# A change to a kernel

A Trainium2 kernel in raw Bass. Each change is traced through the code before it is run; then its result is given, and at the end why.

## The inputs

From the reference program:

~~~python
D_MODEL = 1024
BATCH = 1
SEQ = 256
DEPTH = 1
CTX_LEN = 256
GRID_W = 64
NORM_EPS = 1e-6
SGU_WIDTH = 1024
SGU_GROUPS = 8
SGU_GROUP_DIM = SGU_WIDTH // SGU_GROUPS
CHUNK = 128
TINY_DIM = 64
ATTN_BLOCK = 128
ROPE_BASE = 10000.0
NA_HEADS = 16
NA_HEAD_DIM = 32
NA_WIDTH = NA_HEADS * NA_HEAD_DIM
NA_ROWS = 8
NA_COLS = 16
N_EXPERTS = 64
TOP_K = 8
EXPERT_FF = 256
SHARED_FF = 256
ROUTE_SCALE = 2.5
EXPERT_BLOCK = 128
COL_U = 0
COL_V = COL_U + SGU_WIDTH
COL_TQ = COL_V + SGU_WIDTH
COL_TK = COL_TQ + TINY_DIM
COL_TV = COL_TK + TINY_DIM
COL_NQ = COL_TV + TINY_DIM
COL_NK = COL_NQ + NA_WIDTH
COL_NV = COL_NK + NA_WIDTH
COL_GA = COL_NV + NA_WIDTH
COL_GB = COL_GA + D_MODEL
IN_WIDTH = COL_GB + D_MODEL
DEPTH_2 = 2
HEAD_DIM = 64
SB_HEADS = 8
MOBA_HEADS = 8
SB_WIDTH = SB_HEADS * HEAD_DIM
MOBA_WIDTH = MOBA_HEADS * HEAD_DIM
SB_Q_BLOCK = 128
MOBA_BLOCK = 256
MOBA_TOPK = 3
MOBA_Q_CHUNK = 128
ROPE_THETA = 500000.0
ROPE_DIM = HEAD_DIM // 4
LN_EPS = 1e-5
def setup_inputs(seed=0):
    out = dict(first_inputs(seed))
    for name, value in second_inputs(seed + 1).items():
        if name != "x":
            out[name + "_2"] = value
    return out
def setup_inputs(seed=0):
    import zlib
    import numpy as np
    out = dict(_drawn_inputs(seed))
    spreads = {}
    factors = {'b_in': 4.1, 'sgu_ln_b': 8.0, 'na_rpb': 21.678}
    for name, (base, spread) in spreads.items():
        noise = np.random.default_rng([zlib.crc32(name.encode()), seed]).standard_normal(out[name].shape)
        drawn = base * np.exp(spread * noise) if base else spread * noise
        out[name] = __import__('jax').numpy.asarray(drawn.astype(out[name].dtype))
    for name, factor in factors.items():
        out[name] = (out[name] * factor).astype(out[name].dtype)
    return out
~~~

## The kernel

This version passes the check below. Parts that the changes do not touch are left out, as marked.

~~~python
from contextlib import ExitStack
import numpy as np
import concourse.bass as bass
from concourse import mybir
ALU = mybir.AluOpType
ACT = mybir.ActivationFunctionType
AX_X = mybir.AxisListType.X
F32 = mybir.dt.float32
U32 = mybir.dt.uint32
I32 = mybir.dt.int32
P = 128
D = 1024
S = 256
TT = S // P
KT = D // P
CTX = 256
GRID_W = 64
ROWS = S // GRID_W
NORM_EPS = 1e-6
LN_EPS = 1e-5
GROUPS = 8
TINY = 64
NH, NDH = 16, 32
NW = NH * NDH
NA_ROWS, NA_COLS = 8, 16
E = 64
TOP_K = 8
FF = 256
ROUTE_SCALE = 2.5
CAP = 80
XB = 4
ROUND = 3
COL_U, COL_V, COL_TQ = 0, D, 2 * D
COL_NQ = COL_TQ + 3 * TINY
COL_NK, COL_NV = COL_NQ + NW, COL_NQ + 2 * NW
COL_GA = COL_NQ + 3 * NW
COL_GB = COL_GA + D
L2 = 2
H2, DH2 = 8, 64
W2 = H2 * DH2
ROPE2 = DH2 // 4
DFF = 2816
FT = DFF // P
ALPHA = (2 * L2) ** 0.25
CHUNK = 512
MASKED = -1e30
SLOTS = 9
SLOT = 2048
ARENA = 30464
DR = 6
CONST = {}
_at = 0
for _name, _n in [("ident", P), ("ones", P), ("past01", P), ("future", P), ("own_future", P),
                  ("window", GRID_W), ("zeros", S), ("tcos", TT * 32), ("tsin", TT * 32),
                  ("pcos", TT * 8), ("psin", TT * 8), ("earlier", P), ("slot", CAP), ("expert", E), ("token", TT)]:
    CONST[_name] = (_at, _n)
    _at += _n
N_CONST = _at
def constants():
    c = np.zeros((P, N_CONST), np.float32)
    def put(name, value):
        at, n = CONST[name]
        c[:, at:at + n] = np.asarray(value, np.float32).reshape(P, n)
    q, k = np.arange(P)[:, None], np.arange(P)[None, :]
    put("ident", q == k)
    put("ones", np.ones((P, P)))
    put("past01", k < q)
    put("future", np.where(k <= q, 0.0, MASKED))
    put("own_future", np.where(k < q, 0.0, MASKED))
    cq, ck = (np.arange(P) % GRID_W)[:, None], np.arange(GRID_W)[None, :]
    start = np.clip(cq - NA_COLS // 2, 0, GRID_W - NA_COLS)
    put("window", np.where((ck >= start) & (ck < start + NA_COLS), 0.0, MASKED))
    put("earlier", q < k)
    put("slot", np.broadcast_to(np.arange(1, CAP + 1), (P, CAP)))
# ... lines 75 to 89 left out
    def __init__(self, slots):
        self.slots = list(slots)
        self.at = 0
        self.count = {s: 0 for s in self.slots}
        self.place = {}
        self.owner = {s: None for s in self.slots}
        self.before = {}
        self.in_loop = None
        self.iterations = {}
    def take(self, key):
        s = self.slots[self.at % len(self.slots)]
        assert key not in self.place, key
        self.place[key] = (s, self.count[s], 0)
        self.before[key] = [self.owner[s]] if self.owner[s] is not None else []
        self.owner[s] = key
        self.count[s] += 1
        self.at += 1
        if self.in_loop is not None:
            self.in_loop[1].append(key)
    def loop(self):
        self.in_loop = (self.at, [], dict(self.count), dict(self.owner))
# ... lines 111 to 123 left out
HEAD = [2 * j + side for side in range(P // DH2) for j in range(H2 * DH2 // P)]
ITEMS = [(t, h, CHUNK // (P * (t + 1)), P * (t + 1))
         for t in range(TT) for h in range(0, H2, CHUNK // (P * (t + 1)))]
NI = len(ITEMS)
LAST_OF_TILE = [max(i for i, it in enumerate(ITEMS) if it[0] == t) for t in range(TT)]
NA_STEPS = TT * NH
def plan():
    main, long, hold = Ring([0, 1, 2]), Ring([3, 4, 5, 6]), Ring([7])
    units = Ring(range(SLOTS))
    freed_by, sources, order = {}, {}, []
    def unit(key, job, *source):
        units.take(key)
        freed_by[key] = job
        sources[key] = source
        order.append(key)
    def chunk(key, job, *source):
        for half in range(2):
            unit(key + (half,), job, "rows", *source, half)
# ... lines 142 to 213 left out
    for t in range(TT):
        main.take(("rk", t))
    main.take(("cnt", 0))
    for i in range(2):
        hold.take(("ix", i))
# ... lines 219 to 226 left out
    def expert_step(which, down_which, turn):
        if which is not None:
            unit(("eg", which), ("gu", which), "expert", "w_e_gate")
            unit(("eu", which), ("gu", which), "expert", "w_e_up")
            main.take(("gu", which))
        if turn is not None:
            for half in range(2):
                main.take(("gT", turn, half))
        if down_which is not None:
            unit(("ed", down_which), ("yd", down_which, 1), "expert", "w_e_down")
            for n in range(2):
                long.take(("yd", down_which, n))
# ... lines 239 to 293 left out
        for t in range(TT):
            long.take(("fd", n, t))
    for pair in range(FT // 2 + 1):
        if pair < FT // 2:
            unit(("fg", pair), ("fg", 2 * pair + 1), "ff", "w_ffn_gate_2", pair * FF)
            unit(("fu", pair), ("fg", 2 * pair + 1), "ff", "w_ffn_up_2", pair * FF)
            for f in (2 * pair, 2 * pair + 1):
                main.take(("fg", f))
        if pair:
            d = pair - 1
            after = ("fg", 2 * (d + 2)) if d + 2 < FT // 2 else ("fd", 0, 0) if d + 2 == FT // 2 else ("fd", 1, 1)
            unit(("fd", d), after, "down", "w_ffn_down_2", d * FF)
    for r in (main, long, hold, units):
        r.end_loop(L2)
    banks = {**main.place, **long.place, **hold.place}
    return banks, units, freed_by, sources, order
FILL_NAMES = [("qm", 0), ("km", 0), ("vm", 0), ("gs", 0), ("gs", 1), ("gm", 0), ("gm", 1)]
FILLERS = [(name, n, t) for name, n in FILL_NAMES for t in range(TT)]
LAYER_KEYS = ("l_in", "bs", "bm", "l_wo", "fg", "fu", "fd")
DVE_STEPS_PER_LAYER = 104
def build(nc, a):
    banks, units, freed_by, sources, order = plan()
    ctx = ExitStack()
    with ctx:
        def sb(name, *dims, dt=F32):
            return ctx.enter_context(nc.sbuf_tensor(name, [P, *dims], dt))
        sems = {}
        def sem(name):
            if name not in sems:
                sems[name] = ctx.enter_context(nc.semaphore(name))
            return sems[name]
        psum = [ctx.enter_context(nc.psum_tensor(f"bank{b}", [P, CHUNK], F32)) for b in range(8)]
        bank_full = [sem(f"bank_full{b}") for b in range(8)]
        bank_free = [sem(f"bank_free{b}") for b in range(8)]
        landed = [sem(f"weights_landed{s}") for s in range(SLOTS)]
        ring = sb("weight_ring", SLOTS, SLOT)
        const = sb("const", N_CONST)
        x = sb("x", TT, D)
        cols = sb("cols", 440)
        arena = sb("arena", ARENA)
        token_of = sb("token_of", E + 1, dt=U32)
        token_now = sb("token_now", ROUND, dt=U32)
        row_of = sb("row_of", TT * TOP_K, dt=U32)
        top_e = sb("top_e", TT * TOP_K, dt=U32)
        counts = sb("counts", E + 1, dt=I32)
        def k(name, *dims):
            at, n = CONST[name]
            v = const[:, at:at + n]
            return v
        class Columns:
            def __init__(self):
                self.at = 0
            def take(self, n):
                self.at += n
                assert self.at <= 440
                return cols[:, self.at - n:self.at]
        cc = Columns()
        c_col = cc.take(2 * KT)
        sc_col = cc.take(2 * KT)
        ada_b = cc.take(48)
        mod = cc.take(96)
        gain = cc.take(2 * KT)
        mixA = cc.take(2 * KT)
        in_b = cc.take(8)
        bs = cc.take(GROUPS)
        small = cc.take(64)
        cols_na = cc.take(NA_STEPS), cc.take(NA_STEPS)
        mbn, mbs = cc.take(TT * H2), cc.take(TT * H2)
        w_of, pos_of, row_f = (cc.take(TT * TOP_K) for _ in range(3))
        lnm, lnv = cc.take(2 * TT), cc.take(2 * TT)
        def area(at, *dims):
            n = int(np.prod(dims))
            assert at + n <= ARENA
            v = arena[:, at:at + n]
            if len(dims) == 2:
                return v.rearrange("p (a b) -> p a b", b=dims[1])
            if len(dims) == 3:
                return v.rearrange("p (a b c) -> p a b c", b=dims[1], c=dims[2])
            return v
        posb = area(0, NH, DR, GRID_W)
        ga, gb, mg = area(0, TT, D), area(2048, TT, D), area(4096, TT, D)
        hT = area(6144, KT, 2 * S)
        oaT, mT = area(6144, KT, S), area(8192, KT, S)
        xn, cn = area(10240, TT, D), area(12288, TT, D)
        v_, u_ = xn, cn
        nqT, nkT, nv = area(14336, 4, S), area(15360, 4, 2 * S), area(17408, 4, NW)
        rows = area(14336, 4, D)
        pr, prT = area(19456, 2, CHUNK), area(20480, 2, CHUNK)
        junk = area(19456, 2048)
# ... lines 383 to 396 left out
        rt_b = area(7680, E)
        score, biased, rep_, wt = (area(7744 + 128 * i, TT, E) for i in range(4))
        top = area(8256, TT, 8)
        pos = area(8272, TT, E)
        over = area(8400, TT, E)
# ... lines 402 to 412 left out
        gates = area(10240, 2, TT, D)
        o = area(14336, 2, TT, W2)
        oT = area(16384, 2, 4 * S)
        lmg, lmT = area(18432, TT, D), area(20480, KT, S)
        ln = area(22528, 4, D)
        es, rw, wT_ = area(26624, 2, CHUNK), area(27648, 2, CHUNK), area(28672, 2, CHUNK)
        rope = area(29696, 4, 128)
        fh = area(2048, FT, S)
        silu = area(26624, 2, S)
        def bank(key):
            return psum[banks[key][0]]
        def wait_bank(eng, key, it=0):
            b, n, per = banks[key]
            if n or per:
                eng.wait_ge(bank_free[b], n + it * per)
        def wait_full(eng, key, it=0):
            b, n, per = banks[key]
            eng.wait_ge(bank_full[b], n + 1 + it * per)
        def wait_out(eng, key, it=0):
            b, n, per = banks[key]
            eng.wait_ge(bank_free[b], n + 1 + it * per)
        def full(ins, key):
            ins.then_inc(bank_full[banks[key][0]], 1)
        def out(ins, key):
            ins.then_inc(bank_free[banks[key][0]], 1)
        def wait_around(eng, first, key, it):
            wait_out(eng, first)
            b, n, per = banks[key]
            assert n + 1 > per
            eng.wait_ge(bank_free[b], n + 1 - per + it * per)
        def wait_weights(eng, key, it=0):
            s, n, per = units.place[key]
            eng.wait_ge(landed[s], 16 * (n + 1 + it * per))
        def w(key, rows_, cols_):
            s = units.place[key][0]
            return ring[:, s, 0:rows_ * cols_].rearrange("p (k n) -> p k n", n=cols_)
        pieces = [(COL_TQ, 3 * TINY, ("tiny", 3)), (COL_NV, CHUNK, ("nv", 3))]
        for name, col in (("v", COL_V), ("u", COL_U), ("ga", COL_GA), ("gb", COL_GB)):
            for n in range(2):
                pieces.append((col + n * CHUNK, CHUNK, (name, n, 1)))
        piece_of = {p[2][:-1]: i for i, p in enumerate(pieces)}
        def wait_piece(eng, i):
            eng.wait_ge(sem(f"bias_landed{i % 2}"), 16 * (i // 2 + 1))
        block = ctx.enter_context(nc.Block())
        def overflow(eng, body):
            eng.wait_ge(sem("counts_ready"), 1)
            most = eng.value_load(counts[0:1, E:E + 1], min_val=0, max_val=S)
            with eng.If(most > CAP):
                done = eng.alloc_register(f"over_done_{eng.engine.name}")
                eng.reg_mov(done, 0)
                with eng.Fori(0, E) as e:
                    n = eng.value_load(counts[0:1, bass.ds(e, 1)], min_val=0, max_val=S)
                    with eng.If(n > CAP):
                        body(e, eng.snap(done, min_val=0, max_val=E - 1))
                        eng.reg_add(done, done, 1)
        @block.sync
        def _(sp):
            def load(key, it=0):
                s = units.place[key][0]
                for before in units.before[key]:
                    back = before[0] == "previous iteration"
                    job = freed_by[before[1] if back else before]
                    at = (it - 1) if back else it
                    if not back and units.iterations.get(before) != units.iterations.get(key):
                        at = units.iterations.get(before, 1) - 1
                    b, n, per = banks[job]
                    if back:
                        assert n + 1 > per, (key, job)
                    sp.wait_ge(bank_full[b], n + 1 + at * per)
                    if not isinstance(at, int):
                        sp.sem_inc(sem("slots_freed"), 1)
                kind, *src = sources[key]
                if kind == "rows":
                    name, col, half = src
                    m = a[name][it] if name.endswith("_2") else a[name]
                    dst = w(key, 4, CHUNK)
                    view = m[half * CHUNK:(half + 1) * CHUNK, col:col + CHUNK]
                elif kind == "half":
                    name, col = src
                    m = a[name][it] if name.endswith("_2") else a[name]
                    dst, view = w(key, 4, CHUNK), m[:, col:col + CHUNK]
                elif kind == "tiny":
                    dst, view = w(key, KT, 3 * TINY), a["w_in"][:, COL_TQ:COL_NQ]
                elif kind == "ff":
                    name, col = src
                    m = a[name][it] if name.endswith("_2") else a[name]
                    dst, view = w(key, KT, FF), m[:, col:col + FF]
                elif kind == "down":
                    name, row = src
                    m = a[name][it] if name.endswith("_2") else a[name]
                    dst, view = w(key, 2, D), m[row:row + FF, :]
                else:
                    which = key[1]
                    e = it if it is not None else 0
                    if which == "last":
                        e = E - 1
                    elif which == "first":
                        e = 0
                    else:
                        e = it * ROUND + which + (0 if src[0] == "w_e_down" else 1)
                    view = a[src[0]][e].rearrange("(p k) n -> p k n", p=P)
                    dst = w(key, 2, D) if src[0] == "w_e_down" else w(key, KT, FF)
                    sp.dma_start(dst, view).then_inc(landed[s], 16)
                    return
                sp.dma_start(dst, view.rearrange("(k p) n -> p k n", p=P)).then_inc(landed[s], 16)
            def is_expert(key):
                return key[0] in ("eg", "eu", "ed")
            sp.dma_start(x[:, :, :], a["x"].rearrange("(t p) d -> p t d", p=P)).then_inc(sem("x_landed"), 16)
            sp.dma_start(cn, a["ctx"].rearrange("(t p) d -> p t d", p=P)).then_inc(sem("ctx_landed"), 16)
            for key in order:
                if key[0] not in LAYER_KEYS and (not is_expert(key) or key[1] == "first"):
                    load(key)
            with sp.Fori(0, (E - 1) // ROUND) as it:
                for key in order:
                    if is_expert(key) and key[1] in range(ROUND):
                        load(key, it)
            load(("ed", "last"))
            def loads(e, done):
                sp.wait_ge(sem("over_tensor"), 6 * done + 1)
                for j, (name, rows_, cols_) in enumerate((("w_e_gate", KT, FF), ("w_e_up", KT, FF), ("w_e_down", 2, D))):
                    sp.dma_start(ring[:, j, :].rearrange("p (k n) -> p k n", n=cols_),
                                 a[name][e].rearrange("(k p) n -> p k n", p=P)).then_inc(sem("over_landed"), 16)
            overflow(sp, loads)
            with sp.Fori(0, L2) as layer:
                for key in order:
                    if key[0] in LAYER_KEYS:
                        load(key, layer)
            sp.wait_ge(sem("x_new"), TT + 2 * TT * L2)
            sp.dma_start(a["out"].rearrange("(t p) d -> p t d", p=P), x[:, :, :]).then_inc(sem("stored"), 16)
            sp.wait_ge(sem("stored"), 16)
        @block.gpsimd
        def _(pool):
            def bcast(name, at, n):
                return bass.AP(tensor=a[name].tensor, offset=at, ap=[[0, P], [1, n]])
            s = sem("small_landed")
            pool.dma_start(c_col, a["c_cols"]).then_inc(s, 16)
            pool.dma_start(ada_b, a["b_ada_cols"]).then_inc(s, 16)
            pool.dma_start(gain, a["gains"]).then_inc(s, 16)
            pool.dma_start(in_b, a["b_in_cols"]).then_inc(s, 16)
            pool.dma_start(bs, a["b_s_cols"]).then_inc(s, 16)
            pool.dma_start(const[:, :], a["consts"]).then_inc(s, 16)
            for i, (col, n, _) in enumerate(pieces[:2]):
                pool.dma_start(bias[:, i, 0:n], bcast("b_in", col, n)).then_inc(sem(f"bias_landed{i}"), 16)
            width = 2 * NA_COLS - 1
            table = NH * (2 * NA_ROWS - 1) * width
            pool.dma_start(a["rpb_copies"], bass.AP(tensor=a["na_rpb"].tensor, offset=0, ap=[[0, GRID_W], [1, table]]))\
                .then_inc(sem("copies_stored"), 16)
            pool.wait_ge(sem("copies_stored"), 16)
            for half in range(2):
                first = NA_ROWS - 1 - (TT - 1) * 2 - half
                for r in range(DR):
                    pool.dma_start(
                        posb[half * GRID_W:(half + 1) * GRID_W, :, r, :],
                        bass.AP(tensor=a["rpb_copies"].tensor, offset=(first + r) * width + NA_COLS - 1,
                                ap=[[table - 1, GRID_W], [(2 * NA_ROWS - 1) * width, NH], [1, GRID_W]]),
                    ).then_inc(sem("posb_landed"), 16)
            pool.dma_start(ln_g, bcast("sgu_ln_g", 0, D)).then_inc(sem("sgu_landed"), 16)
            pool.dma_start(ln_b, bcast("sgu_ln_b", 0, D)).then_inc(sem("sgu_landed"), 16)
            pool.dma_start(wsT, a["w_sT"]).then_inc(sem("sgu_landed"), 16)
            pool.dma_start(w_tiny[0:TINY, :], a["tiny_w_o"]).then_inc(sem("sgu_landed"), 16)
            pool.wait_ge(s, 16 * 6)
            pool.wait_ge(sem("posb_landed"), 16 * 2 * DR)
            flat = posb.rearrange("p h r c -> p (h r) c")
            nc.gpsimd.tensor_tensor(flat, flat, k("window").unsqueeze(1).to_broadcast([P, NH * DR, GRID_W]),
                                    ALU.add).then_inc(sem("posb_ready"), 1)
            for i, (col, n, _) in enumerate(pieces):
                if i >= 2:
# ... lines 580 to 587 left out
            def gather(e, slot):
                nc.gpsimd.tensor_copy(token_now[0:CAP, slot:slot + 1], token_of[0:CAP, bass.ds(e, 1)])\
                    .then_inc(sem("token_now_ready"), 1)
                pool.wait_ge(sem("token_now_ready"), e + 1)
                pool.sem_inc(sem("gathers_begun"), 1)
                nc.gpsimd.indirect_dma_start(
                    out=xg[0:CAP, slot, :], out_offset=None, in_=a["h2_rows"],
                    in_offset=bass.IndirectOffsetOnAxis(ap=token_now[0:CAP, slot:slot + 1], axis=0),
                ).then_inc(sem(f"gathered{slot}"), 16)
            pool.wait_ge(sem("h2_stored"), 16)
# ... lines 598 to 612 left out
            for i in range(TT * TOP_K):
                if i >= 4:
                    pool.wait_ge(sem("row_added"), i - 3)
                nc.gpsimd.indirect_dma_start(
                    out=back[:, i % 4, :], out_offset=None, in_=a["expert_rows"].rearrange("e c d -> (e c) d"),
                    in_offset=bass.IndirectOffsetOnAxis(ap=row_of[:, i:i + 1], axis=0),
                ).then_inc(sem(f"returned{i % 4}"), 16)
            with pool.Fori(0, L2) as layer:
                pool.wait_ge(sem("x_new"), TT + 2 * TT * layer)
                for j, name in enumerate(("ln_mix_g_2", "ln_mix_b_2", "ln_ffn_g_2", "ln_ffn_b_2")):
                    row = a[name][layer]
                    pool.dma_start(ln[:, j, :], row.partition_broadcast(P)).then_inc(sem("ln_landed"), 16)
        def wait_weights_of_item(eng, i, it):
            if i < NI:
                eng.wait_ge(sem("stick_weights"), NI * it + i + 1)
            else:
                wait_out(eng, ("sc", i), it)
        @block.tensor
        def _(pe):
            mm = nc.tensor.matmul
            def turn(dst, src, m=P):
                return nc.tensor.transpose(dst, src, k("ident")[0:m, 0:m])
            def turns(key, pieces_, it=0):
                wait_bank(pe, key, it)
                for j, src in enumerate(pieces_):
                    last = turn(bank(key)[0:src.shape[1], j * P:(j + 1) * P], src)
                full(last, key)
            def turn_tiles(key, src, g, it=0):
                turns(key, [src[:, t, (2 * g + j) * P:(2 * g + j + 1) * P] for j in range(2) for t in range(TT)], it)
            def token_major(key, left, t, units_, kts, it=0, cols_=CHUNK, done=True):
                wait_bank(pe, key, it)
                n = 0
                for uk in units_:
                    wait_weights(pe, uk, it)
                    wv = w(uk, kts, cols_)
                    for j in range(kts):
                        last = mm(bank(key)[:, 0:cols_], left[:, n, t * P:(t + 1) * P], wv[:, j, :],
                                  start=(n == 0), stop=(n == kts * len(units_) - 1))
                        n += 1
                full(last, key)
            def feature_major(key, right, tokens, units_, fts, it=0):
                wait_bank(pe, key, it)
                for s_, f in enumerate(fts):
                    for n in range(KT):
                        uk = units_[n // 4]
                        if s_ == 0 and n % 4 == 0:
                            wait_weights(pe, uk, it)
                        last = mm(bank(key)[:, s_ * tokens:(s_ + 1) * tokens],
                                  w(uk, 4, CHUNK)[:, n % 4, f * P:(f + 1) * P], right[:, n, 0:tokens],
                                  start=(n == 0), stop=(n == KT - 1))
                full(last, key)
            def both(key):
                return [key + (0,), key + (1,)]
            def modulation(job, chunks):
                wait_bank(pe, job)
                for i, n in enumerate(chunks):
                    for u in both(("ada", n)):
                        wait_weights(pe, u)
                    for f in range(4):
                        for kt in range(KT):
                            at = 2 * (4 * i + f)
                            last = mm(bank(job)[:, at:at + 2], w(("ada", n, kt // 4), 4, CHUNK)[:, kt % 4, f * P:(f + 1) * P],
                                      sc_col[:, 2 * kt:2 * kt + 2], start=(kt == 0), stop=(kt == KT - 1))
                full(last, job)
# ... lines 677 to 804 left out
            def gate_up(key, right, gk, uk, f, f_in_unit, it=0):
                wait_bank(pe, key, it)
                for j, unit_key in enumerate((gk, uk)):
                    wait_weights(pe, unit_key, it)
                    for kt in range(KT):
                        last = mm(bank(key)[:, j * S:(j + 1) * S], w(unit_key, KT, FF)[:, kt, f_in_unit * P:(f_in_unit + 1) * P],
                                  right[:, kt, :], start=(kt == 0), stop=(kt == KT - 1))
                full(last, key)
            pe.wait_ge(sem("chosen"), TT)
            for t in range(TT):
# ... lines 815 to 818 left out
                full(last, ("rk", t))
            wait_bank(pe, ("cnt", 0))
            for t in range(TT):
                last = mm(bank(("cnt", 0))[:, 0:E], k("ones"), rep_[:, t, :], start=(t == 0), stop=(t == TT - 1))
            full(last, ("cnt", 0))
            for i, batches in enumerate((range(1), range(1, E // XB))):
                wait_bank(pe, ("ix", i))
# ... lines 826 to 849 left out
            def turn_rows(which, slot, it=0):
                for half in range(2):
                    key = ("gT", which, half)
                    wait_bank(pe, key, it)
                    for j in range(4):
                        src = xg[0:CAP, slot, :].rearrange("c (p k) -> c k p", k=KT)[:, 4 * half + j, :]
                        last = turn(bank(key)[:, j * CAP:(j + 1) * CAP], src, CAP)
                    full(last, key)
            def expert_hidden(which, slot, it=0):
                key = ("gu", which)
                wait_bank(pe, key, it)
                for j, u in enumerate(("eg", "eu")):
                    wait_weights(pe, (u, which), it)
                    wv = w((u, which), KT, FF).rearrange("p k (m f) -> p k f m", f=2)
                    for f in range(2):
                        at = (2 * j + f) * CAP
                        for kt in range(KT):
                            last = mm(bank(key)[:, at:at + CAP], wv[:, kt, f, :], xgT[:, slot, kt * CAP:(kt + 1) * CAP],
                                      start=(kt == 0), stop=(kt == KT - 1))
                full(last, key)
            def expert_down(which, slot, it=0):
                wait_weights(pe, ("ed", which), it)
                for n in range(2):
                    key = ("yd", which, n)
                    wait_bank(pe, key, it)
                    for f in range(2):
                        last = mm(bank(key)[0:CAP, :], hid[:, slot, f * CAP:(f + 1) * CAP],
                                  w(("ed", which), 2, D)[:, f, n * CHUNK:(n + 1) * CHUNK], start=(f == 0), stop=(f == 1))
                    full(last, key)
            pe.wait_ge(sem("gathered0"), 16)
            turn_rows("first", 0)
            for half in range(2):
                wait_out(pe, ("gT", "first", half))
            expert_hidden("first", 0)
            pe.wait_ge(sem("gathered1"), 16)
            turn_rows("second", 1)
            with pe.Fori(0, (E - 1) // ROUND) as it:
                for j in range(ROUND):
                    for half in range(2):
                        if j:
                            wait_out(pe, ("gT", j - 1, half), it)
                        else:
                            wait_around(pe, ("gT", "second", half), ("gT", ROUND - 1, half), it)
                    expert_hidden(j, (j + 1) % ROUND, it)
                    s_ = (j + 2) % ROUND
                    pe.wait_ge(sem(f"gathered{s_}"), 16 * (it + (2 if s_ < 2 else 1)))
                    turn_rows(j, s_, it)
                    if j:
                        wait_out(pe, ("gu", j - 1), it)
                    else:
                        wait_around(pe, ("gu", "first"), ("gu", ROUND - 1), it)
                    expert_down(j, j, it)
            wait_out(pe, ("gu", ROUND - 1), (E - 1) // ROUND - 1)
            expert_down("last", 0)
            def products(e, done):
                pe.wait_ge(sem("over_landed"), 48 * (done + 1))
                pe.wait_ge(sem("over_vector"), 6 * done + 1)
                for f in range(2):
                    for j in range(2):
                        wv = ring[:, j, :].rearrange("p (k n) -> p k n", n=FF)
                        for kt in range(KT):
                            last = mm(psum[f][:, j * S:(j + 1) * S], wv[:, kt, f * P:(f + 1) * P], h2T[:, kt, :],
                                      start=(kt == 0), stop=(kt == KT - 1))
                    last.then_inc(sem("over_tensor"), 1)
                pe.wait_ge(sem("over_vector"), 6 * done + 3)
                wv = ring[:, 2, :].rearrange("p (k n) -> p k n", n=D)
                for n in range(2):
                    for t in range(TT):
                        for f in range(2):
                            last = mm(psum[2 + 2 * n + t][:, :], ffs[:, f, t * P:(t + 1) * P],
                                      wv[:, f, n * CHUNK:(n + 1) * CHUNK], start=(f == 0), stop=(f == 1))
                        last.then_inc(sem("over_tensor"), 1)
            for n in range(2):
                wait_out(pe, ("yd", "last", n))
            pe.sem_inc(sem("over_tensor"), 1)
            overflow(pe, products)
            with pe.Fori(0, L2) as layer:
                pe.wait_ge(sem("x_new"), TT + 2 * TT * layer)
                for g in range(4):
                    turn_tiles(("l_xT", g), x, g, layer)
                for g in range(4):
                    wait_out(pe, ("l_xT", g), layer)
                for name in ("qs", "ks"):
                    for p in range(2):
                        feature_major((name, p), xT, S, both(("l_in", name)), (2 * p, 2 * p + 1), layer)
                for t in range(TT):
                    token_major(("vs", t), xT, t, both(("l_in", "vs")), 4, layer)
                for name in ("qs", "ks", "vs"):
                    for p in range(2):
                        wait_out(pe, (name, p), layer)
                for i in range(2 * NI + 2):
                    if i < 2 * NI:
                        b = i // NI
                        if i == NI:
                            for name in ("qmT", "kmT"):
                                for p in range(2):
                                    wait_out(pe, (name, p), layer)
                            for t in range(TT):
                                wait_out(pe, ("vm", 0, t), layer)
                        t, h0, nh, keys = ITEMS[i % NI]
# ... lines 950 to 1029 left out
        def _(act):
            A = nc.scalar.activation
# ... lines 1032 to 1101 left out
            def silus(job, it=0):
                for f in range(2):
                    wait_full(act, (job, f), it)
                    A(act_ff[:, f, :], bank((job, f))[:, 0:S], ACT.Silu).then_inc(sem("silu_done"), 1)
# ... lines 1106 to 1108 left out
            def rows_out(which, slot, it=0):
                wait_full(act, ("gT", which, 0), it)
                out(A(xgT[:, slot, 0:4 * CAP], bank(("gT", which, 0))[:, 0:4 * CAP], ACT.Copy), ("gT", which, 0))
            def silu_of(which, slot, it=0):
                wait_full(act, ("gu", which), it)
                A(sil[:, slot, :], bank(("gu", which))[:, 0:2 * CAP], ACT.Silu).then_inc(sem("sil_done"), 1)
            def output(which, slot, it, row):
                act.wait_ge(sem(f"rows_stored{slot}"), 16 * (it + 1))
                wait_full(act, ("yd", which, 0), it)
                out(A(ys[0:CAP, slot, 0:CHUNK], bank(("yd", which, 0))[0:CAP, :], ACT.Copy), ("yd", which, 0))
                for n in range(2):
                    wait_out(act, ("yd", which, n), it)
                act.dma_start(a["expert_rows"][row], ys[0:CAP, slot, :]).then_inc(sem(f"rows_stored{slot}"), 16)
            for s_ in range(ROUND):
                act.sem_inc(sem(f"rows_stored{s_}"), 16)
            rows_out("first", 0)
            silu_of("first", 0)
# ... lines 1126 to 1131 left out
            output("last", 0, (E - 1) // ROUND, E - 1)
            def silus_over(e, done):
                for f in range(2):
                    act.wait_ge(sem("over_tensor"), 6 * done + 2 + f)
                    A(act_ff[:, f, :], psum[f][:, 0:S], ACT.Silu).then_inc(sem("over_scalar"), 1)
            overflow(act, silus_over)
            act.wait_ge(sem("sums3"), 1)
            A(small[:, 34:36], small[:, 32:34], ACT.Sqrt).then_inc(sem("roots3"), 1)
# ... lines 1140 to 1204 left out
        def _(dve):
            V = nc.vector
            own = sem("vector_step")
            count = [0, 0, 0]
            def step(ins, it=0):
                ins.then_inc(own, 1)
                count[0] += 1
                return ins
            def settle(it=None):
                dve.wait_ge(own, count[0] if it is None else count[0] + it * count[2])
            def rms(src, at, slot):
                for t in range(TT):
                    step(V.tensor_tensor_reduce(junk[:, 0:D], src[:, t, :], src[:, t, :], 1.0 / D, NORM_EPS,
                                                ALU.mult, ALU.add, small[:, at + t:at + t + 1]))
                    settle()
# ... lines 1220 to 1235 left out
            def add_bias(key, f0, nf):
                out(V.tensor_tensor(m3[:, f0:f0 + nf, :], bank(key)[:, 0:2 * nf].rearrange("p (f w) -> p f w", w=2),
                                    ada_b[:, f0:f0 + nf].unsqueeze(2).to_broadcast([P, nf, 2]), ALU.add), key)
                wait_out(dve, key)
# ... lines 1240 to 1254 left out
            def biased_out(key, dst, n=CHUNK, lo=0):
                wait_full(dve, key)
                i = piece_of[key[:-1]]
                wait_piece(dve, i)
                out(V.tensor_tensor(dst, bank(key)[:, lo:n], bias[:, i % 2, lo:n], ALU.add), key)
# ... lines 1260 to 1275 left out
                def table(name):
                    tab = k(name)[:, t * 32:(t + 1) * 32].rearrange("p (a f) -> p a f", f=16)
                    return tab
# ... lines 1279 to 1301 left out
            def na_out(t):
                dve.wait_ge(sem("na_summed"), NH * (t + 1))
                step(V.reciprocal(cols_na[1][:, t * NH:(t + 1) * NH], cols_na[1][:, t * NH:(t + 1) * NH]))
                settle()
                out(V.tensor_tensor(ob[:, t, :].rearrange("p (h d) -> p h d", d=NDH),
                                    bank(("nO", t))[:, :].rearrange("p (h d) -> p h d", d=NDH),
                                    cols_na[1][:, t * NH:(t + 1) * NH].unsqueeze(2).to_broadcast([P, NH, NDH]),
                                    ALU.mult), ("nO", t))
# ... lines 1310 to 1411 left out
                    wait_out(dve, ("wo", n, t))
                    step(V.tensor_tensor(x[:, t, c], x[:, t, c], ga[:, t, c], ALU.add))
            settle()
            for t in range(TT):
                last = V.tensor_tensor_reduce(junk[:, 0:D], x[:, t, :], x[:, t, :], 1.0 / D, NORM_EPS,
                                              ALU.mult, ALU.add, small[:, 24 + t:25 + t])
                if t == 0:
                    step(last)
                    settle()
            last.then_inc(sem("sums2"), 1)
            dve.wait_ge(sem("roots2"), 1)
            step(V.reciprocal(small[:, 26:28], small[:, 26:28]))
            settle()
            for t in range(TT):
                step(V.scalar_tensor_tensor(out=h2[:, t, :], in0=x[:, t, :], scalar=small[:, 26 + t:27 + t],
                                            in1=rows[:, 2, :], op0=ALU.mult, op1=ALU.mult))
                settle()
                V.tensor_tensor(h2[:, t, :], h2[:, t, :], rows[:, 3, :], ALU.add).then_inc(sem("h2_ready"), 1)
            dve.wait_ge(sem("router_landed"), 32)
            for t in range(TT):
                wait_out(dve, ("rt", t))
                step(V.tensor_tensor(biased[:, t, :], score[:, t, :], rt_b, ALU.add))
                settle()
                step(V.max(top[:, t, :], biased[:, t, :]))
                settle()
                step(V.match_replace(rep_[:, t, :], top[:, t, :], biased[:, t, :], MASKED))
                settle()
                step(V.tensor_tensor(rep_[:, t, :], rep_[:, t, :], biased[:, t, :], ALU.not_equal))
                settle()
                step(V.tensor_tensor_reduce(wt[:, t, :], rep_[:, t, :], score[:, t, :], 1.0, 0.0, ALU.mult, ALU.add,
                                            small[:, 28 + t:29 + t]))
                settle()
                step(V.reciprocal(small[:, 30 + t:31 + t], small[:, 28 + t:29 + t]))
                settle()
                step(V.tensor_scalar(wt[:, t, :], wt[:, t, :], small[:, 30 + t:31 + t], ROUTE_SCALE, ALU.mult, ALU.mult))
                V.max_index(top_e[:, t * TOP_K:(t + 1) * TOP_K], top[:, t, :], biased[:, t, :]).then_inc(sem("chosen"), 1)
            dve.wait_ge(sem("chosen"), TT)
            for t in range(TT):
                wait_full(dve, ("rk", t))
                out(V.scalar_tensor_tensor(out=pos[:, t, :], in0=bank(("rk", t))[:, 0:E], scalar=1.0, in1=rep_[:, t, :],
                                           op0=ALU.add, op1=ALU.mult), ("rk", t))
            wait_full(dve, ("cnt", 0))
            step(V.tensor_reduce(small[:, 36:37], bank(("cnt", 0))[:, 0:E], AX_X, ALU.max))
            out(V.tensor_copy(counts[:, 0:E], bank(("cnt", 0))[:, 0:E]), ("cnt", 0))
            step(V.memset(token_of[:, :], 0))
            settle()
            V.tensor_copy(counts[:, E:E + 1], small[:, 36:37]).then_inc(sem("counts_ready"), 1)
            for t in range(TT):
                wait_out(dve, ("rk", t))
            def onehots(b):
                for t in range(TT):
                    if b >= ROUND and b - ROUND >= 1:
                        dve.wait_ge(sem("onehot_used"), b - ROUND)
                    elif b == ROUND:
                        dve.wait_ge(sem("slots_found"), 1)
                    V.tensor_tensor(onehot[:, b % ROUND, t * XB * CAP:(t + 1) * XB * CAP].rearrange("p (e c) -> p e c", e=XB),
                                    k("slot").unsqueeze(1).to_broadcast([P, XB, CAP]),
                                    pos[:, t, XB * b:XB * (b + 1)].unsqueeze(2).to_broadcast([P, XB, CAP]),
                                    ALU.is_equal).then_inc(sem("onehot_ready"), 1)
            onehots(0)
            dve.wait_ge(sem("slots_found"), 1)
            out(V.tensor_copy(token_of[0:CAP, 0:XB], bank(("ix", 0))[0:CAP, 0:XB]), ("ix", 0))
            for b in range(1, E // XB):
                onehots(b)
            dve.wait_ge(sem("slots_found"), 2)
            out(V.tensor_copy(token_of[0:CAP, XB:E], bank(("ix", 1))[0:CAP, XB:E]), ("ix", 1))
            for f in range(2):
                dve.wait_ge(sem("silu_done"), f + 1)
                out(V.tensor_tensor(ffs[:, f, :], act_ff[:, f, :], bank(("shg", f))[:, S:2 * S], ALU.mult), ("shg", f))
            for t in range(TT):
                at = t * TOP_K
                step(V.tensor_copy(row_f[:, at:at + TOP_K], top_e[:, at:at + TOP_K]))
                step(V.tensor_scalar(over[:, t, :], pos[:, t, :], float(CAP), None, ALU.is_gt))
            settle()
            for t in range(TT):
                step(V.tensor_tensor(over[:, t, :], over[:, t, :], wt[:, t, :], ALU.mult))
                for j in range(TOP_K):
                    at = t * TOP_K + j
                    for src, dst in ((pos, pos_of), (wt, w_of)):
                        step(V.scalar_tensor_tensor(out=biased[:, t, :],
                                                    in0=k("expert"), scalar=row_f[:, at:at + 1], in1=src[:, t, :],
                                                    op0=ALU.is_equal, op1=ALU.mult, accum_out=dst[:, at:at + 1]))
                        settle()
            step(V.scalar_tensor_tensor(out=row_f, in0=row_f, scalar=float(CAP), in1=pos_of, op0=ALU.mult, op1=ALU.add))
            step(V.tensor_scalar(pos_of, pos_of, float(CAP), None, ALU.is_le))
            settle()
            step(V.tensor_tensor(w_of, w_of, pos_of, ALU.mult))
            step(V.scalar_tensor_tensor(out=row_f, in0=row_f, scalar=-1.0, in1=pos_of, op0=ALU.add, op1=ALU.mult))
            settle()
            V.tensor_copy(row_of[:, :], row_f).then_inc(sem("row_of_ready"), 1)
            for n in range(2):
                for t in range(TT):
                    wait_full(dve, ("shd", n, t))
                    out(V.tensor_copy(y[:, t, n * CHUNK:(n + 1) * CHUNK], bank(("shd", n, t))[:, :]), ("shd", n, t))
            for n in range(2):
                for t in range(TT):
                    wait_out(dve, ("shd", n, t))
            def rows_out(which, slot, it=0):
                wait_full(dve, ("gT", which, 1), it)
                out(V.tensor_copy(xgT[:, slot, 4 * CAP:], bank(("gT", which, 1))[:, 0:4 * CAP]), ("gT", which, 1))
            def hidden(which, slot, e, it=0):
                dve.wait_ge(sem("sil_done"), e + 1)
                out(V.tensor_tensor(hid[:, slot, :], sil[:, slot, :], bank(("gu", which))[:, 2 * CAP:4 * CAP], ALU.mult),
                    ("gu", which))
            def output(which, slot, it=0):
                dve.wait_ge(sem(f"rows_stored{slot}"), 16 * (it + 1))
                wait_full(dve, ("yd", which, 1), it)
                out(V.tensor_copy(ys[0:CAP, slot, CHUNK:], bank(("yd", which, 1))[0:CAP, :]), ("yd", which, 1))
            rows_out("first", 0)
            hidden("first", 0, 0)
            rows_out("second", 1)
            with dve.Fori(0, (E - 1) // ROUND) as it:
                for j in range(ROUND):
                    hidden(j, (j + 1) % ROUND, it * ROUND + j + 1, it)
                    rows_out(j, (j + 2) % ROUND, it)
                    output(j, j, it)
            output("last", 0, (E - 1) // ROUND)
            dve.sem_inc(sem("over_vector"), 1)
            def sums(e, done):
                for f in range(2):
                    dve.wait_ge(sem("over_scalar"), 2 * done + f + 1)
                    V.tensor_tensor(ffs[:, f, :], act_ff[:, f, :], psum[f][:, S:2 * S], ALU.mult)\
                        .then_inc(sem("over_vector"), 1)
                for n in range(2):
                    for t in range(TT):
                        c = slice(n * CHUNK, (n + 1) * CHUNK)
                        dve.wait_ge(sem("over_tensor"), 6 * done + 4 + 2 * n + t)
                        V.scalar_tensor_tensor(out=y[:, t, c], in0=psum[2 + 2 * n + t][:, :], scalar=over[:, t, bass.ds(e, 1)],
                                               in1=y[:, t, c], op0=ALU.mult, op1=ALU.add).then_inc(sem("over_vector"), 1)
                dve.wait_ge(sem("over_vector"), 6 * done + 7)
            overflow(dve, sums)
            for i in range(TT * TOP_K):
                t = i // TOP_K
                dve.wait_ge(sem(f"returned{i % 4}"), 16 * (i // 4 + 1))
                if i % TOP_K:
                    dve.wait_ge(sem("row_added"), i)
                V.scalar_tensor_tensor(out=y[:, t, :], in0=back[:, i % 4, :], scalar=w_of[:, i:i + 1], in1=y[:, t, :],
                                       op0=ALU.mult, op1=ALU.add).then_inc(sem("row_added"), 1)
            dve.wait_ge(sem("row_added"), TT * TOP_K)
            for t in range(TT):
                step(V.tensor_tensor(y[:, t, :], y[:, t, :], rows[:, 1, :], ALU.mult))
                settle()
                step(V.tensor_tensor(x[:, t, :], x[:, t, :], y[:, t, :], ALU.add))
                settle()
            for t in range(TT):
                last = V.tensor_tensor_reduce(junk[:, 0:D], x[:, t, :], x[:, t, :], 1.0 / D, NORM_EPS,
                                              ALU.mult, ALU.add, small[:, 32 + t:33 + t])
                if t == 0:
                    step(last)
                    settle()
            last.then_inc(sem("sums3"), 1)
            dve.wait_ge(sem("roots3"), 1)
            step(V.reciprocal(small[:, 34:36], small[:, 34:36]))
            settle()
            dve.wait_ge(sem("fin_landed"), 16)
            for t in range(TT):
                V.scalar_tensor_tensor(out=x[:, t, :], in0=x[:, t, :], scalar=small[:, 34 + t:35 + t],
                                       in1=fin_g, op0=ALU.mult, op1=ALU.mult).then_inc(sem("x_new"), 1)
            dve.wait_ge(sem("x_new"), TT)
            before = count[0]
            count[2] = DVE_STEPS_PER_LAYER
            with dve.Fori(0, L2) as layer:
                def layer_norm(jobs, g, b, which):
                    for n in range(2):
                        for t in range(TT):
                            c = slice(n * CHUNK, (n + 1) * CHUNK)
                            wait_full(dve, (jobs, n, t), layer)
                            out(V.scalar_tensor_tensor(out=x[:, t, c], in0=x[:, t, c], scalar=ALPHA,
                                                       in1=bank((jobs, n, t))[:, :], op0=ALU.mult, op1=ALU.add), (jobs, n, t))
                    for n in range(2):
                        for t in range(TT):
                            wait_out(dve, (jobs, n, t), layer)
                    for t in range(TT):
                        for n in range(2):
                            step(V.bn_stats(small[:, 40 + 6 * n:46 + 6 * n], x[:, t, n * CHUNK:(n + 1) * CHUNK]))
                        settle(layer)
                        dve.sem_inc(sem("stats_read"), 1)
                        step(V.bn_aggr(lnm[:, 2 * t:2 * t + 2], small[:, 40:52]))
                        settle(layer)
# ... lines 1591 to 1617 left out
                    def table(name):
                        return k(name)[:, t * half:(t + 1) * half].unsqueeze(1).to_broadcast([P, H2, half])
# ... lines 1620 to 1644 left out
                def heads_of(ap, nh):
                    return ap.rearrange("p (h k) -> p h k", h=nh)
                def stick_b(i):
# ... lines 1648 to 1658 left out
                    for j in range(nh):
                        back = slice((j + 1) * keys - 1, j * keys - 1 if j else None, -1)
                        step(V.tensor_tensor_scan(r_[:, back], e_[:, back], k("zeros")[:, 0:keys], 0.0, ALU.add, ALU.add))
                    settle(layer)
                    out(V.tensor_tensor(r_, z, r_, ALU.subtract), ("sc", i))
# ... lines 1664 to 1667 left out
                def block_max(i):
                    t, h0, nh, keys = ITEMS[i]
                    key = ("sc", NI + i)
                    wait_full(dve, key, layer)
                    diag = heads_of(bank(key)[:, :], nh)[:, :, keys - P:keys]
                    step(V.tensor_tensor(diag, diag, k("future").unsqueeze(1).to_broadcast([P, nh, P]), ALU.add))
                    settle(layer)
                    hh = t * H2 + h0
                    step(V.tensor_reduce(mbn[:, hh:hh + nh], heads_of(bank(key)[:, :], nh), AX_X, ALU.max))
                    settle(layer)
                    V.tensor_scalar(mbn[:, hh:hh + nh], mbn[:, hh:hh + nh], -1.0, None, ALU.mult).then_inc(sem("mb_max"), 1)
# ... lines 1679 to 1727 left out
def kernel(**inputs):
    import concourse.bacc as bacc
    from concourse.bass_utils import run_bass_kernel_spmd
    def arr(name):
        return np.asarray(inputs[name])
    def columns(v):
        return v.reshape(-1, P).T
# ... lines 1735 to 1756 left out
    for name, value in data.items():
        value = np.ascontiguousarray(value)
        arrays["in_" + name] = value
        handles[name] = nc.dram_tensor("in_" + name, value.shape, mybir.dt.from_np(value.dtype), kind="ExternalInput").ap()
    handles["out"] = nc.dram_tensor("out_0", (S, D), F32, kind="ExternalOutput").ap()
    handles["rpb_copies"] = nc.dram_tensor("rpb_copies", (GRID_W, data["na_rpb"].size), F32, kind="Internal").ap()
    handles["h2_rows"] = nc.dram_tensor("h2_rows", (S, D), F32, kind="Internal").ap()
    handles["expert_rows"] = nc.dram_tensor("expert_rows", (E, CAP, D), F32, kind="Internal").ap()
# ... lines 1765 to 1768 left out
~~~

## The check

Each version is built for the chip and then run in the instruction-level simulator with its race detector on. The run must end, and the outputs must be finite and agree with the reference within bounds. A version can fail by a data race, a semaphore race, a deadlock, NaN or inf, wrong values, a read of memory that it has not written, or a refusal by the build. The simulator fills memory that was never written with NaN and refuses most reads of bytes that still belong to an earlier tile.

## Change 1, to the kernel above

~~~diff
--- before.py
+++ after.py
@@ -27,7 +27,7 @@
 TOP_K = 8
 FF = 256
 ROUTE_SCALE = 2.5
-CAP = 80
+CAP = 65
 XB = 4
 ROUND = 3
 COL_U, COL_V, COL_TQ = 0, D, 2 * D
~~~

### Trace

1. There is one hunk, with one line: `CAP = 80` becomes `CAP = 65`. It alters the "slot" constant (and `N_CONST`), `token_now`/`token_of` rows, `xg[0:CAP]`, `xgT`, `sil`, `hid`, `onehot`, `ys`, the DRAM `expert_rows` (64, 65, 1024), the row arithmetic, the `float(CAP)` compares, and the threshold in `overflow`. No semaphore name or bank assignment changes.

2. Do shapes stay legal? `turn_rows` transposes [65, 128] pieces with `k("ident")[0:65, 0:65]` into columns j*65; the last ends at 260. `expert_hidden` uses four blocks of 65, again 260 fp32 of 512. `xgT` needs 8*65 = 520 columns: ScalarE fills 0:260 and VectorE `4 * CAP:` fills 260:520. Every offset is a multiple of 4 bytes, because all the data is fp32 or 4-byte integers. `expert_down` writes partitions 0:65, so three quadrants, and each group starts with `start=(f == 0)`. Everything starts at partition 0. All of this holds.

3. Does the DMA `a["expert_rows"][row]` from `ys[0:65, slot, :]` still count to 16? The Trainium skill's DMA page says that HWDGE uses the largest k up to 16 that divides the slowest dimension, here 13, and that the sequencer posts the other 3. `rows_stored{slot}` still reaches 16 per store, so the waits at `16 * (it + 1)` close.

4. Are row indices right? `row_f` is e*65 + pos, then minus 1 and times (pos <= 65). Maximum: 63*65+65-1 = 4159, the last row of 64*65. A token at pos 66 gets weight 0 and row 0, a row that has been written. Its weight sits instead in `over`, by `ALU.is_gt`. Unused slots name token 0, a valid row. Values are split exactly between the two paths.

5. Space only shrinks: `onehot`, `xg` and `const` have smaller or equal extents. The area lines and `constants` are partly left out. The printed `put("slot", ...)` follows `CAP`.

6. The threshold: `with eng.If(most > CAP)`. A largest expert load of 66 to 80 was skipped before and now enters the branch. The mean load is 256*8/64 = 32, but shared biases and modulation can make experts uneven. The actual maximum is not printed. The branch must therefore be traced.

7. Counts inside, done = 0: PE incs `over_tensor` to 1; SP passes `6 * done + 1` = 1 and loads ring slots 0, 1, 2; PE waits `over_landed` 48 and `over_vector` 1. Two incs bring `over_tensor` to 3, ScalarE waits 2 and 3, and VectorE raises `over_vector` to 3. PE passes 3, its four products bring `over_tensor` to 7, and VectorE waits 4 to 7 and ends at 7. For done = 1 SP waits 7, PE waits 96 and 7. A middle trip, done = 2, starts at 13. No deadlock, and the psum reuse is ordered.

8. What follows on SP after the last overflowing expert? `loads` issues three DMAs into `ring[:, j, :]` for j = 0..2 and returns. Next comes `with sp.Fori(0, L2) as layer`, whose `load(key, layer)` writes all nine ring slots. Its waits are `sp.wait_ge(bank_full[b], ...)` on jobs in `freed_by`. Could one cover the overflow reads?

9. The overflow products increment only `over_tensor`, never `bank_full`. In layer 0 the first owners displaced in slots 0..2 are pre-layer units, whose jobs completed before PE's `sem_inc(sem("over_tensor"), 1)`. A "previous iteration" wait at layer 0 is for n + 1 - per, not above the pre-loop count, so it also passes. `end_loop` is left out, but no printed wait in `load` names `over_tensor` or `over_landed`.

10. So with one overflowing expert, SP issues `over_landed` DMAs to slots 0..2 and then layer loads into the same slots, while the former are in flight and PE has yet to read `ring[:, j, :]`. The DMA page states that DMAs through one engine or queue are not ordered without a completion wait. This is both write against write and write against PE read.

11. Other ends of the branch: VectorE waits `6 * done + 7` before `y` is used again, and the layer's PE work waits on `x_new`. Those close. Only the ring on SP is open.

12. Weighing: if no expert exceeds 65, the smaller buffers work and nothing changes. If one does, the unordered ring writes are met in the transition to the layers. A capacity of 80, rather than 64, hints at loads above 64. The forecast is a data race on the weight ring, with real uncertainty about whether the branch is entered.

Verdict before the run: it fails with a data race (chance of passing: 38 in 100).

### Result

The version failed with a data race.

~~~text
RaceCondition: Single-core race (core 0)
WRITE(weight_ring) without proper synchronization with prior op WRITE(weight_ring) that updates over_landed to 16, but this WRITE only waited on over_landed >= 0. Both are SDMA packets (numbered per (queue, engine) ring, over the whole run, in the order their producers registered them): prior is packets on HWDGE queue of SP (qSPDynamicHW) engines 0,1,2,3,4,5,6,7,8,9,10,11,12,13,14,15 (#254 on engine 0); current is packets on HWDGE queue of SP (qSPDynamicHW) engines 0,1,2,3,4,5,6,7,8,9,10,11,12,13,14,15 (#257 on engine 0): same ring (engine 0), but no packet from #254 up to (not including) #257 [cut]
Prior Instruction I-300 :  SP DMACopy out=[dt.float32@weight_ring_set:[[18432, 128], [256, 8], [1, 256]], R64[SP_bcreg0_lo:SP_bcreg0_hi]] in=[dt.float32@in_w_e_gate_set:R[SP_tmp_298][[256, 128], [32768, 8], [1, 256]], R64[SP_bcreg0_lo:SP_bcreg0_hi]] queue=qSPDynamicHW mode=Copy oob_is_err=True cce_op=AluOpType.bypass single_packet=False ant_dge_precooked=True  update:S[over_landed]+=16
Current Instruction I-328 :  SP DMACopy out=[dt.float32@weight_ring_set:[[18432, 128], [512, 4], [1, 512]], R64[SP_bcreg0_lo:SP_bcreg0_hi]] in=[dt.float32@in_w_in_2_set:R[SP_tmp_326][[5120, 128], [655360, 4], [1, 512]], R64[SP_bcreg0_lo:SP_bcreg0_hi]] queue=qSPDynamicHW mode=Copy oob_is_err=True cce_op=AluOpType.bypass single_packet=False ant_dge_precooked=True  update:S[weights_landed0]+=16
~~~

## Trying a fix

Step 10 found it: prior I-300, the `w_e_gate` load that updates `over_landed`, and current I-328, a layer load updating `weights_landed0`, both write slot 0 of `weight_ring` unordered. SP must wait until the expert's last product has read the ring.

~~~diff
--- before.py
+++ after.py
@@ -533,4 +533,5 @@
                     sp.dma_start(ring[:, j, :].rearrange("p (k n) -> p k n", n=cols_),
                                  a[name][e].rearrange("(k p) n -> p k n", p=P)).then_inc(sem("over_landed"), 16)
+                sp.wait_ge(sem("over_tensor"), 6 * done + 7)
             overflow(sp, loads)
             with sp.Fori(0, L2) as layer:
~~~

PE passes `over_landed` at 48 * (done + 1) before its products, and its sixth increment brings `over_tensor` to 6 * done + 7, so the new wait orders both the landings and the ring reads before any layer load. No engine needs a later SP step to reach that count, so no deadlock arises. The remaining risk is a fault hidden further on, in the overflow sums or a left-out buffer overlap; that seems small. Chance of passing: 84 in 100.

The patched version passed the check.

The run confirms that the wait closes the race, in the simulator only; the patched version was not run on a chip. This cures the fault: SP refills the ring after the expert's last landing and last read. Between two overflowing experts it adds nothing, since the next `loads` waits for that same count. It gives up the overlap of the first layer loads with the last such expert's products, even for slots 3 to 8.

## Why change 1 failed

The deciding rule is in the Trainium skill's DMA page: a later DMA's write is not ordered after an earlier DMA's write, even on one queue, without a wait on the earlier one's completion. The passing kernel ends its overflow code the same way; at 80 its protection was most likely a branch never taken. A chip could therefore be harmed, with mixed weights in slot 0; likely PE could also read layer weights as expert weights (not run).

The trace in hindsight. The forecast was right, and by the real cause; steps 8 and 10 decided it, and both hold for slots 0 to 2. Recounted: 13 engines for 65 rows with 3 increments posted at once, 4159 as last row, and 1, 3 and 7 on `over_tensor` all hold. The message settles step 6's doubt: the branch is entered. Step 9's account of displaced owners rested partly on the left-out `end_loop` and unit order, but the gap it found is borne out. Step 12's hint from 80 against 64 was a guess. The message does not name the PE read of step 10; the wait in the patched version covers it too.

To carry over. When a change can open a branch that was not taken before, trace the branch as new code, including its exit: check that each refill of a shared buffer is ordered, by a wait or a chain of waits, after the buffer's last landing and last reader.
